# A change to a kernel

A Trainium2 kernel in Tile. Each change is traced through the code before it is run; then its result is given, and at the end why.

## The inputs

From the reference program:

~~~python
D_MODEL = 1024
BATCH = 1
SEQ = 1024
DEPTH = 1
HEAD_DIM = 64
MIX_WIDTH = D_MODEL
N_FOX_HEADS = MIX_WIDTH // (2 * HEAD_DIM)
N_SWA_HEADS = MIX_WIDTH // (2 * HEAD_DIM)
N_SWA_KV_HEADS = 2
SWA_GROUP = N_SWA_HEADS // N_SWA_KV_HEADS
WINDOW = 128
Q_BLOCK = 128
ROPE_THETA = 10000.0
N_MEM = 256
N_XATTN_HEADS = 4
XATTN_HEAD_DIM = D_MODEL // N_XATTN_HEADS
N_GROUPS = 4
EXPERTS_PER_GROUP = 8
N_EXPERTS = N_GROUPS * EXPERTS_PER_GROUP
TOP_K_IN_GROUP = 2
D_EXPERT = 512
ROW_BLOCK = 128
LN_EPS = 1e-5
FOX_W = N_FOX_HEADS * HEAD_DIM
SWA_Q_W = N_SWA_HEADS * HEAD_DIM
SWA_KV_W = N_SWA_KV_HEADS * HEAD_DIM
IN_SIZES = (FOX_W, FOX_W, FOX_W, N_FOX_HEADS, SWA_Q_W, SWA_KV_W, SWA_KV_W)
IN_PROJ_W = sum(IN_SIZES)
kernel_name = 'hybrid_fox_swa_sink_hmoe_deepnorm'
~~~

The reference program's inputs, by name, type and shape:

~~~text
x: float32 [1, 1024, 1024]
mem: float32 [1, 256, 1024]
positions: int32 [1, 1024]
w_in: float32 [1, 1024, 2312]
b_forget: float32 [1, 8]
sinks: float32 [1, 8]
w_mix_out: float32 [1, 1024, 1024]
ln_mix_g: float32 [1, 1024]
ln_mix_b: float32 [1, 1024]
w_xq: float32 [1, 1024, 1024]
w_xkv: float32 [1, 1024, 2048]
w_xout: float32 [1, 1024, 1024]
ln_x_g: float32 [1, 1024]
ln_x_b: float32 [1, 1024]
w_route_group: float32 [1, 1024, 4]
b_route_group: float32 [1, 4]
w_route_expert: float32 [1, 4, 1024, 8]
b_route_expert: float32 [1, 4, 8]
w_exp_gate: float32 [1, 32, 1024, 512]
w_exp_up: float32 [1, 32, 1024, 512]
w_exp_down: float32 [1, 32, 512, 1024]
ln_ffn_g: float32 [1, 1024]
ln_ffn_b: float32 [1, 1024]
~~~

## The kernel

This version passes the check below. Parts that the changes do not touch are left out, as marked.

~~~python
import math
from contextlib import ExitStack
import numpy as np
import concourse.bass as bass
import concourse.tile as tile
from concourse import mybir
from concourse._compat import with_exitstack
F32 = mybir.dt.float32
F32R = mybir.dt.float32r
BF16 = mybir.dt.bfloat16
I32 = mybir.dt.int32
U32 = mybir.dt.uint32
AF = mybir.ActivationFunctionType
OP = mybir.AluOpType
AX = mybir.AxisListType
P = 128
T = 1024
NT = T // P
D = 1024
ND = D // P
NEXP = 32
DE = 512
NEG = -1.0e30
ALPHA = 2.0 ** 0.25
EPS = 1e-5
SLOTS = 46
WSLOTS = 31
CAPE = 1024
FAR = 1 << 20
def f(ap):
    return ap.bitcast(F32)
def MANUAL(tc):
    return None
@with_exitstack
def layer(ctx, tc, xT, x, memT, pos, wqk, wv, wf, wsq, wskv, b_forget, sinks, w_out, g1, b1,
          wxkv, wxqT, wxo, g2, b2, wr, br, wgu, wd, g3, b3, invf, out, dbg=None):
    nc = tc.nc
    consts = ctx.enter_context(tc.tile_pool(name="consts", bufs=1))
    sm = ctx.enter_context(tc.tile_pool(name="small", bufs=2))
    ps = ctx.enter_context(tc.tile_pool(name="ps", bufs=1, space=bass.MemoryType.PSUM))
    dr = ctx.enter_context(tc.tile_pool(name="dr", bufs=1, space=bass.MemoryType.DRAM))
    pools = ExitStack()
    s4p = pools.enter_context(tc.tile_pool(name="s4", bufs=SLOTS))
# ... lines 44 to 46 left out
    def s4(name, shape=(P, 1024), dt=F32):
        return s4p.tile(list(shape), dt, tag="s4", name=name)
    def pw1(name, shape=(P, 512), dt=F32):
        return ps.tile(list(shape), dt, tag="w", name=name, bufs=4)
    def pS(name, shape=(P, 1024)):
        return ps.tile(list(shape), F32, tag="S", name=name, bufs=2)
    pav = pw1
    mm = nc.tensor.matmul
    def split(raw, hi, lo):
        nc.scalar.activation(hi, raw, AF.Copy)
        nc.vector.tensor_sub(lo, raw, f(hi))
    def mm3(o, ah, al, bh, bl, st, sp):
        mm(o, ah, bh, start=st, stop=False, skip_group_check=True)
        mm(o, ah, bl, start=False, stop=False, skip_group_check=True)
        mm(o, al, bh, start=False, stop=sp, skip_group_check=True)
    class Stream:
        def __init__(self, name, srcs, shape, ahead=2):
            self.name, self.srcs, self.shape, self.ahead = name, srcs, list(shape), ahead
            self.raw, self.hl = {}, {}
            self.nl = self.ns = 0
        def load(self, n):
            while self.nl < min(n, len(self.srcs)):
                r = s4(self.name + "r", self.shape)
                nc.sync.dma_start(r, self.srcs[self.nl])
                self.raw[self.nl] = r
                self.nl += 1
        def split(self, n):
            self.load(n)
            while self.ns < min(n, len(self.srcs)):
                hi, lo = s4(self.name + "h", self.shape, F32R), s4(self.name + "l", self.shape, F32R)
                split(self.raw.pop(self.ns), hi, lo)
                self.hl[self.ns] = (hi, lo)
                self.ns += 1
        def get(self, i, pre=1):
            self.split(i + 1)
            self.load(i + 1 + self.ahead)
            self.split(i + 1 + pre)
            return self.hl.pop(i)
    def weave(main, fill):
        for want in main:
            got = 0.0
            while got < want:
                c = next(fill, None)
                if c is None:
                    break
                got += c
    def drain(g):
        for _ in g:
            pass
    def bcast(name, src, pool=None, n=D):
        v_ = s4(name, (P, n)) if pool is None else pool.tile([P, n], F32, name=name)
        nc.gpsimd.dma_start(v_, bass.AP(tensor=src.tensor, offset=src.offset, ap=[[0, P], [1, n]]))
        return v_
    oT_d = dr.tile([NT, P, ND, P], F32, name="oT_d")
    h1_d = dr.tile([T, D], F32, name="h1_d")
    h2_d = dr.tile([T, D], F32, name="h2_d")
    c_d = dr.tile([8, T], F32, name="c_d")
    xr, kvr = [], []
    wf_sb = consts.tile([P, ND, 32], F32, name="wf_sb")
# ... lines 106 to 115 left out
    bf_sb = consts.tile([8, 1], F32, name="bf_sb")
    nc.gpsimd.dma_start(bf_sb, b_forget)
    jp = consts.tile([P, P], I32, name="jp")
    nc.gpsimd.iota(jp, pattern=[[1, P]], base=0, channel_multiplier=-1)
    identF = consts.tile([P, P], F32, name="identF")
    nc.vector.tensor_scalar(identF, jp, 0.0, None, op0=OP.is_equal)
    identR = consts.tile([P, P], F32R, name="identR")
    nc.vector.tensor_copy(identR, identF)
    identB = consts.tile([P, P], BF16, name="identB")
    nc.vector.tensor_copy(identB, identF)
    low = consts.tile([P, P], BF16, name="low")
    nc.vector.tensor_scalar(low, jp, 0.0, None, op0=OP.is_gt)
    onesB = consts.tile([P, P], BF16, name="onesB")
    nc.vector.memset(onesB, 1.0)
    maskW = consts.tile([P, 2, 256], BF16, name="maskW")
    mask0 = consts.tile([P, 2, 256], BF16, name="mask0")
# ... lines 132 to 136 left out
    causal = consts.tile([P, P], BF16, name="causal")
    nc.vector.tensor_scalar(causal, jp, 0.0, -NEG, op0=OP.is_gt, op1=OP.mult)
    sel = consts.tile([P, 8], F32, name="sel")
# ... lines 140 to 142 left out
    SQ = Stream("wsq", [wsq[2 * a:2 * a + 2].rearrange("k p c -> p k c") for a in range(4)], (P, 2, 512))
    WV = Stream("wv", [wv[h, 4 * a:4 * a + 4].rearrange("k p c -> p k c") for h in range(2) for a in range(2)],
                (P, 4, 256))
    QK = Stream("wqk", [wqk[i] for i in range(8)], (P, 8, P))
    WK = Stream("wk", [wxkv[c] for c in range(8)], (P, 8, P))
    WO = Stream("wo", [w_out[k] for k in range(ND)], (P, 1024))
    XQ = Stream("wxq", [wxqT[c] for c in range(8)], (P, 1024))
    WVm = Stream("wvm", [wxkv[8 + c] for c in range(8)], (P, 8, P))
    XO = Stream("wxo", [wxo[c] for c in range(8)], (P, 1024))
    ME = [Stream("mem", [memT[4 * a:4 * a + 4].rearrange("k p m -> p k m") for a in range(2)], (P, 4, 256))
          for _ in range(2)]
    KV = [pS("pkv", (P, 4, 256)) for _ in range(2)]
# ... lines 155 to 184 left out
    if True:
        rt = s4("rt", (P, 4, NT, 32))
        pi = consts.tile([P, NT], I32, name="pi")
        nc.gpsimd.dma_start(pi, pos)
        pf_ = consts.tile([P, NT], F32, name="pf_")
        nc.vector.tensor_copy(pf_, pi)
        iv = consts.tile([P, 32], F32, name="iv")
        nc.gpsimd.dma_start(iv, bass.AP(tensor=invf.tensor, offset=invf.offset, ap=[[0, P], [1, 32]]))
# ... lines 193 to 195 left out
        c1 = 6.28125
        c2_ = float(np.float32(np.round((2 * math.pi - c1) * 2.0 ** 21) / 2.0 ** 21))
        c3 = float(np.float32(2 * math.pi - c1 - c2_))
# ... lines 199 to 206 left out
        lim = 3.1415925
# ... lines 208 to 213 left out
    nsink = consts.tile([P, 8], F32, name="nsink")
    sinkB = consts.tile([P, 8], F32, name="sinkB")
    nc.gpsimd.dma_start(sinkB, bass.AP(tensor=sinks.tensor, offset=sinks.offset, ap=[[0, P], [1, 8]]))
# ... lines 217 to 219 left out
    KH = [s4("KH", dt=F32R) for _ in range(2)]
    KL = [s4("KL", dt=F32R) for _ in range(2)]
    Vs = s4("Vs", (P, NT, P))
    def rope_(o, z, n, t):
        t2 = s4("t2", (P, n, 2, 32))
        z4 = z.rearrange("p (h a d) -> p h a d", a=2, d=32)
        o4 = o.rearrange("p (h a d) -> p h a d", a=2, d=32)
        cb = cosT[:, t, None, :].to_broadcast([P, 2 * n, 32])
        sb = sinT[:, t, None, :].to_broadcast([P, n, 32])
        nc.vector.tensor_mul(o.rearrange("p (h d) -> p h d", d=32), z.rearrange("p (h d) -> p h d", d=32), cb)
        nc.vector.tensor_mul(t2[:, :, 0], z4[:, :, 1], sb)
        nc.vector.tensor_mul(t2[:, :, 1], z4[:, :, 0], sb)
        nc.gpsimd.tensor_sub(o4[:, :, 0], o4[:, :, 0], t2[:, :, 0])
        nc.gpsimd.tensor_add(o4[:, :, 1], o4[:, :, 1], t2[:, :, 1])
    def k_rope(t):
        src = KV[t // 4][:, t % 4]
        nc.scalar.activation(Vs[:, t, :], src[:, 128:256], AF.Copy)
        kt = sm.tile([P, P], F32, name="kt")
        rope_(kt, src[:, 0:128], 2, t)
        nk = sm.tile([P, 4, 2, 64], F32R, name="nk", tag="o2k")
        k3 = kt.rearrange("p (h d) -> p h d", d=64)
        for c in range(2):
            nc.scalar.activation(nk[:, 0:2, c], k3, AF.Copy)
            nc.vector.tensor_sub(nk[:, 2:4, c], k3, f(nk[:, 0:2, c]))
        return nk
    def k_flip(t, nk):
        ts = slice(t * P, t * P + P)
        nk2 = nk.rearrange("p h a d -> p h (a d)")
        pt = pw1("ptk", (P, 4, P), F32R)
        for a in range(4):
            nc.tensor.transpose(pt[:, a], nk2[:, a], identR)
        for g in range(2):
            nc.vector.tensor_copy(KH[g][:, ts], f(pt[:, g]))
            nc.scalar.activation(KL[g][:, ts], f(pt[:, 2 + g]), AF.Copy)
# ... lines 254 to 264 left out
        ns = s4("ns", (P, 8, 2, 64), F32R)
# ... lines 266 to 269 left out
    def q_flip(t):
        n2 = qst[t].rearrange("p h a d -> p h (a d)")
        qs_t = s4("qsw", (P, 8, P), F32R)
        for b in range(2):
            pt = pw1("ptq", (P, 4, P), F32R)
            for a in range(4):
                nc.tensor.transpose(pt[:, a], n2[:, 4 * b + a], identR)
            if b:
                nc.vector.tensor_copy(qs_t[:, 4:8], f(pt))
            else:
                nc.scalar.activation(qs_t[:, 0:4], f(pt), AF.Copy)
        qst[t] = qs_t
    V = {}
    def v_proj(half, t):
        if t % 4 == 0:
            V[half, t // 4] = s4("V", (P, 4, 256))
        pv = pw1("pv", (P, 256))
        ts = slice(t * P, t * P + P)
        for k in range(ND):
            h_, l_ = WV.hl[2 * half + k // 4]
            mm3(pv, xh[k][:, ts], xl[k][:, ts], h_[:, k % 4], l_[:, k % 4], k == 0, k == ND - 1)
            yield 328
        nc.scalar.activation(V[half, t // 4][:, t % 4], pv, AF.Copy)
    def swa_main():
        st = {}
        def score(t, g):
# ... lines 296 to 299 left out
            S = pS("Ss", (P, 4, 256))
# ... lines 301 to 308 left out
        def soft1(t, g):
            S = st[t, g]
            m_ = sm.tile([P, 4], F32, name="m_")
            nc.vector.tensor_reduce(m_, S, axis=AX.X, op=OP.max, negate=True)
            nc.vector.tensor_tensor(m_, m_, nsink[:, 4 * g:4 * g + 4], op=OP.min)
            es = sm.tile([P, 4], F32, name="es")
            nc.vector.tensor_sub(es, m_, nsink[:, 4 * g:4 * g + 4])
            nc.scalar.activation(es, es, AF.Exp)
            l_ = sm.tile([P, 4], F32, name="l_")
# ... lines 318 to 322 left out
        def soft2(t, g):
            p_, l_, es = st[t, g]
            nc.vector.tensor_add(l_, l_, es)
            nc.vector.reciprocal(l_, l_)
            for j in range(4):
                nc.vector.tensor_scalar(p_[:, j], p_[:, j], l_[:, j:j + 1], None, op0=OP.mult)
        def flip(t, g):
            p_ = st[t, g][0]
            pw = s4("ptw", (P, 2, 512))
            for kb in range(2 if t else 1):
                pt = pw1("ptp", (P, 4, P))
                for j in range(4):
                    nc.tensor.transpose(pt[:, j], p_[:, j, kb * P:kb * P + P], identF)
                if kb:
                    nc.vector.tensor_copy(pw[:, kb], pt.rearrange("p a b -> p (a b)"))
                else:
                    nc.scalar.activation(pw[:, kb], pt.rearrange("p a b -> p (a b)"), AF.Copy)
            st[t, g] = pw
        def value(t):
            av = pw1("avs")
            nk = 2 if t else 1
            for kb in range(nk):
                for g in range(2):
                    mm(av[64 * g:64 * g + 64, :], Vs[:, max(t - 1, 0) + kb, 64 * g:64 * g + 64],
                       st[t, g][:, kb], start=kb == 0, stop=kb == nk - 1, skip_group_check=True)
            o_ = sm.tile([P, 4, P], F32, name="osw", tag="o2k")
            nc.scalar.activation(o_.rearrange("p a b -> p (a b)"), av, AF.Copy)
            nc.gpsimd.dma_start(oT_d[t][:, 4:8, :], o_)
# ... lines 351 to 375 left out
    def fill1():
        for t in range(2, NT):
            yield from q_proj(t)
            yield from v_proj(0, t - 2)
        QK.load(2)
        yield from v_proj(0, 6)
        yield from v_proj(0, 7)
        WV.split(4)
        for t in range(NT):
            yield from v_proj(1, t)
            if t == 3:
                QK.split(1)
# ... lines 388 to 406 left out
    def fox_proj(p, res):
        QS = []
        hi, lo = QK.get(2 * p)
# ... lines 410 to 422 left out
        KS = [s4("KS", (P, T), F32R) for _ in range(2)]
        K2 = s4("K2", (P, T), F32R)
        hi, lo = QK.get(2 * p + 1)
# ... lines 426 to 436 left out
        CB = [bcast("cB", c_d[2 * p + h, :]) for h in range(2)]
        res.append((QS, KS, K2, CB))
    def fox_main(p, QS, KS, K2, CB, scale):
        st, PT = {}, {}
        def score(i, h):
# ... lines 442 to 444 left out
            S = pS("S")
# ... lines 446 to 455 left out
            m_ = sm.tile([P, 1], F32, name="fm")
# ... lines 457 to 459 left out
            l_ = sm.tile([P, 1], F32, name="fl")
            nc.scalar.activation(p_[:, 0:n], S[:, 0:n], AF.Exp, bias=m_, scale=-1.0, accum_out=l_)
            st[i, h] = (p_, l_)
        def soft2(i, h):
            n = (i + 1) * P
            p_, l_ = st[i, h]
            nc.vector.reciprocal(l_, l_)
            nc.vector.tensor_scalar(p_[:, 0:n], p_[:, 0:n], l_, None, op0=OP.mult)
        def flip(i, h):
            p_, _ = st.pop((i, h))
            for a in range((i + 4) // 4):
                if i % 2 == 0:
                    PT[i // 2, h, a] = s4("PT", (P, 4, 256))
                w = min(4, i + 1 - 4 * a)
                if (i // 2, h, a) not in PT:
                    PT[i // 2, h, a] = s4("PT", (P, 4, 256))
                pt = pw1("ptf", (P, 4, P))
                for j in range(w):
                    nc.tensor.transpose(pt[:, j], p_[:, (4 * a + j) * P:(4 * a + j + 1) * P], identF)
                dst = PT[i // 2, h, a][:, 0:w, (i % 2) * P:(i % 2) * P + P]
                if a == 0:
                    nc.scalar.activation(dst, pt[:, 0:w], AF.Copy)
                else:
                    nc.vector.tensor_copy(dst, pt[:, 0:w])
        def value(i2):
# ... lines 485 to 495 left out
            o_ = sm.tile([P, 2, P], F32, name="ofx", tag="o2k")
# ... lines 497 to 538 left out
    nhalf = consts.tile([P, 1], F32, name="nhalf")
    nc.vector.memset(nhalf, -0.5)
    def norm1(y, res_, o):
        nc.vector.scalar_tensor_tensor(o, res_, ALPHA, y, op0=OP.mult, op1=OP.add)
        st6 = sm.tile([P, 2, 6], F32, name="st6")
        for a in range(2):
            nc.vector.bn_stats(st6[:, a], o[:, a * 512:a * 512 + 512])
        mv = sm.tile([P, 2], F32, name="mv")
        nc.vector.bn_aggr(mv, st6)
        rs = sm.tile([P, 1], F32, name="rs")
        nc.gpsimd.tensor_scalar(rs, mv[:, 1:2], EPS, None, op0=OP.add)
        nc.gpsimd.tensor_tensor(rs, rs, nhalf, op=OP.pow)
        return mv, rs
    def norm2(t_, mv, rs, g, b, o):
        nc.vector.scalar_tensor_tensor(t_, t_, mv[:, 0:1], g, op0=OP.subtract, op1=OP.mult)
        nc.vector.scalar_tensor_tensor(o, t_, rs, b, op0=OP.mult, op1=OP.add)
# ... lines 555 to 557 left out
    def ld_o(t):
        if t < NT:
            raw_o[t] = s4("ot", (P, ND, P))
            nc.sync.dma_start(raw_o[t], oT_d[t])
    def ld_x(t):
        if t < NT:
            raw_x[t] = s4("xt")
            nc.sync.dma_start(raw_x[t], x[t * P:t * P + P, :])
    def sp_o(t):
        if t < NT:
            a, b = s4("oh", (P, ND, P), F32R), s4("ol", (P, ND, P), F32R)
            split(raw_o.pop(t), a, b)
            o_hl[t] = (a, b)
    h1T, h1s = {}, {}
    def h1_flip(t):
        h1 = h1s.pop(t)
        a_, b_ = s4("h1h", (P, ND, P), F32R), s4("h1l", (P, ND, P), F32R)
        for n in range(2):
            pt = pw1("pth", (P, 4, P))
            for j in range(4):
                nc.tensor.transpose(pt[:, j], h1[:, (4 * n + j) * P:(4 * n + j + 1) * P], identF)
            split(pt, a_[:, 4 * n:4 * n + 4], b_[:, 4 * n:4 * n + 4])
        h1T[t] = (a_, b_)
# ... lines 581 to 634 left out
    def x_flip(t):
        p8 = pxs.pop(t).rearrange("p a (c b) -> p (a c) b", b=P)
        th, tl = s4("Pxh", (P, 8, P), F32R), s4("Pxl", (P, 8, P), F32R)
        for n in range(2):
            pt = pw1("ptx", (P, 4, P))
            for j in range(4):
                nc.tensor.transpose(pt[:, j], p8[:, 4 * n + j], identF)
            split(pt, th[:, 4 * n:4 * n + 4], tl[:, 4 * n:4 * n + 4])
        pTx[t] = (th, tl)
    for t in range(NT):
        a_, b_ = h1T.pop(t)
        S = pS("Sx", (P, 4, 256))
# ... lines 647 to 653 left out
        m_ = sm.tile([P, 4], F32, name="xm")
        nc.vector.tensor_reduce(m_, S, axis=AX.X, op=OP.max)
        nc.vector.tensor_scalar(m_, m_, -0.0625, None, op0=OP.mult)
        p_ = s4("Px", (P, 4, 256))
        l_ = sm.tile([P, 4], F32, name="xl_")
# ... lines 659 to 705 left out
    wr_sb = consts.tile([P, ND, 36], F32, name="wr_sb")
    nc.gpsimd.dma_start(wr_sb, wr)
    brB = bcast("brB", br, consts, 36)
    logit = consts.tile([P, NT, 36], F32, name="logit")
    i36 = consts.tile([P, 36], I32, name="i36")
    nc.gpsimd.iota(i36, pattern=[[1, 36]], base=0, channel_multiplier=0)
    desc = consts.tile([P, 36], F32, name="desc")
    nc.vector.tensor_scalar(desc, i36, -1.0, 64.0, op0=OP.mult, op1=OP.add)
    base = consts.tile([P, 36], F32, name="base")
    nc.vector.tensor_scalar(base[:, 0:4], i36[:, 0:4], 1024.0, None, op0=OP.mult)
    nc.vector.tensor_scalar(base[:, 4:36], i36[:, 4:36], -4.0, 1024.0, op0=OP.add, op1=OP.mult)
    tok = consts.tile([P, NT], I32, name="tok")
    nc.gpsimd.iota(tok, pattern=[[P, NT]], base=0, channel_multiplier=1)
    M36 = consts.tile([P, NT, 36], BF16, name="M36")
    Mc = consts.tile([P, NT + 1, 36], BF16, name="Mc")
    nc.vector.memset(Mc[:, 0], 0.0)
    prow = consts.tile([P, NT, 8], I32, name="prow")
    nc.vector.memset(prow, 0)
    far = s4("far", (P, 512), I32)
    nc.vector.memset(far, FAR)
    y_d = dr.tile([2 * T, D], F32, name="y_d")
# ... lines 727 to 730 left out
    asg = consts.tile([P, NT, 2], I32, name="asg")
    for c in range(2):
        nc.gpsimd.iota(asg[:, :, c], pattern=[[2 * P, NT]], base=c, channel_multiplier=2)
    rec_d = dr.tile([NEXP * CAPE, 1], I32, name="rec_d")
    grec_d = dr.tile([4 * T, 8], I32, name="grec_d")
# ... lines 736 to 738 left out
    def first_max(v, m, n, nt, oh):
        dsc = desc[:, None, 0:n].to_broadcast([P, nt, n])
        nc.vector.tensor_tensor(oh, v, m[:, :, None].to_broadcast([P, nt, n]), op=OP.is_equal)
        nc.vector.tensor_mul(oh, oh, dsc)
        w_ = sm.tile([P, NT], F32, name="w_")
        nc.vector.tensor_reduce(w_[:, 0:nt], oh, axis=AX.X, op=OP.max)
        nc.vector.tensor_tensor(oh, oh, w_[:, 0:nt, None].to_broadcast([P, nt, n]), op=OP.is_equal)
    def route(t0, nt):
        ts = slice(t0, t0 + nt)
        lg = logit[:, ts, 0:4]
        q_ = sm.tile([P, nt, 8], F32, name="rq")
        mg, sg, e1, e2, dx, g1_, g2_ = [q_[:, :, i] for i in range(7)]
        ex = sm.tile([P, nt, 4], F32, name="rex")
        goh = sm.tile([P, nt, 4], F32, name="goh")
        nc.vector.tensor_reduce(mg, lg, axis=AX.X, op=OP.max)
        nc.vector.tensor_sub(ex, lg, mg[:, :, None].to_broadcast([P, nt, 4]))
        nc.scalar.activation(ex, ex, AF.Exp)
        nc.vector.tensor_reduce(sg, ex, axis=AX.X, op=OP.add)
        first_max(lg, mg, 4, nt, goh)
        big = sm.tile([P, nt, 4], F32, name="big")
        nc.vector.tensor_scalar(big, goh, -NEG, NEG, op0=OP.mult, op1=OP.add)
        el = sm.tile([P, nt, 32], F32, name="el")
        for t in range(nt):
# ... lines 762 to 764 left out
        oh1 = sm.tile([P, nt, 32], F32, name="oh1")
        oh2 = sm.tile([P, nt, 32], F32, name="oh2")
        nc.vector.tensor_reduce(e1, el, axis=AX.X, op=OP.max)
        first_max(el, e1, 32, nt, oh1)
        nc.vector.scalar_tensor_tensor(el, oh1, 2.0 * NEG, el, op0=OP.mult, op1=OP.add)
        nc.vector.tensor_reduce(e2, el, axis=AX.X, op=OP.max)
        first_max(el, e2, 32, nt, oh2)
        nc.vector.tensor_sub(dx, e2, e1)
        nc.scalar.activation(dx, dx, AF.Exp)
        nc.vector.scalar_tensor_tensor(sg, dx, 1.0, sg, op0=OP.add, op1=OP.mult)
        gates = prow[:, ts, 3:5].bitcast(F32)
        nc.vector.reciprocal(g1_, sg)
# ... lines 777 to 781 left out
        for t in range(nt):
            mm(pr[:, t], low, M36[:, t0 + t], start=True, stop=False)
            mm(pr[:, t], onesB, Mc[:, t0 + t], start=False, stop=True)
            nc.vector.tensor_add(Mc[:, t0 + t + 1], Mc[:, t0 + t], M36[:, t0 + t])
        rk = sm.tile([P, nt, 36], F32, name="rk")
        nc.vector.tensor_add(rk, pr, base[:, None, :].to_broadcast([P, nt, 36]))
        pw = sm.tile([P, nt, 3], F32, name="pw")
        nc.vector.tensor_mul(goh, goh, rk[:, :, 0:4])
        nc.vector.tensor_mul(oh1, oh1, rk[:, :, 4:36])
        nc.vector.tensor_mul(oh2, oh2, rk[:, :, 4:36])
        nc.vector.tensor_reduce(pw[:, :, 0], goh, axis=AX.X, op=OP.add)
        nc.vector.tensor_reduce(pw[:, :, 1], oh1, axis=AX.X, op=OP.add)
        nc.vector.tensor_reduce(pw[:, :, 2], oh2, axis=AX.X, op=OP.add)
        nc.vector.tensor_copy(prow[:, ts, 1:3], pw[:, :, 1:3])
        nc.vector.tensor_copy(prow[:, ts, 0], tok[:, ts])
        gp = sm.tile([P, NT], I32, name="gp")
        nc.vector.tensor_copy(gp[:, 0:nt], pw[:, :, 0])
        for t in range(nt):
            new = []
            for c in (1, 2):
                new.append(nc.gpsimd.indirect_dma_start(
                    out=rec_d, out_offset=bass.IndirectOffsetOnAxis(ap=prow[:, t0 + t, c:c + 1], axis=0),
                    in_=asg[:, t0 + t, c - 1:c], in_offset=None))
            new.append(nc.gpsimd.indirect_dma_start(
                out=grec_d, out_offset=bass.IndirectOffsetOnAxis(ap=gp[:, t:t + 1], axis=0),
                in_=prow[:, t0 + t, :], in_offset=None))
            for i_ in new:
                for j_ in scat:
                    tc.declare_no_dep(i_.ins, j_.ins, reason="distinct slots")
                scat.append(i_)
    WG = {}
    def ld_w(e, ks):
        if e < NEXP:
            for k in ks:
                w_ = wp.tile([P, 1024], F32, tag="w", name="wgu" if k < ND else "wd")
                nc.sync.dma_start(w_, wgu[e, k * P:k * P + P].rearrange("p a c -> p (a c)") if k < ND
                                  else wd[e, (k - ND) * P:(k - ND + 1) * P])
                WG[e, k] = w_
    h2s, hrs = {}, {}
    def ld_h1(t):
        if t < NT:
            hrs[t] = s4("hr")
            nc.sync.dma_start(hrs[t], h1_d[t * P:t * P + P, :])
    def h2_flip(t):
        h2 = h2s.pop(t)
        h2T = s4("h2T", (P, ND, P))
        for n in range(2):
            pt = pw1("pt2", (P, 4, P))
            for j in range(4):
                nc.tensor.transpose(pt[:, j], h2[:, (4 * n + j) * P:(4 * n + j + 1) * P], identF)
            nc.scalar.activation(h2T[:, 4 * n:4 * n + 4], pt, AF.Copy)
        return h2T
    def h2_route(t, h2T):
        pl = pw1("pl", (P, 36))
        for k in range(ND):
            mm(pl, h2T[:, k], wr_sb[:, k], start=k == 0, stop=k == ND - 1)
        nc.vector.tensor_add(logit[:, t], pl, brB)
        route(t, 1)
    ld_h1(0)
    for t in range(NT):
        th, tl = pTx.pop(t)
        py = pS("py2")
        ld_h1(t + 1)
        for k in range(8):
            for n in range(2):
                c = slice(n * 512, n * 512 + 512)
                mm3(py[:, c], th[:, k], tl[:, k], Bh[k][:, c], Bl[k][:, c], k == 0, k == 7)
            if k == 4 and t > 0:
                h2T = h2_flip(t - 1)
            if k == 6 and t > 0:
                h2_route(t - 1, h2T)
        h2 = s4("h2")
        mv, rs = norm1(py, hrs.pop(t), h2)
        norm2(h2, mv, rs, g2v, b2v, h2)
        nc.gpsimd.dma_start(h2_d[t * P:t * P + P, :], h2)
        h2s[t] = h2
    h2_route(NT - 1, h2_flip(NT - 1))
    if dbg == "h2":
        for t in range(NT):
            d_ = s4("d_")
            nc.sync.dma_start(d_, h2_d[t * P:t * P + P, :])
            nc.sync.dma_start(out[t * P:t * P + P, :], d_)
        return
    pools.close()
    m4p = ctx.enter_context(tc.tile_pool(name="m4", bufs=1, reuse_waits="tile"))
    def m4(name, tag, bufs, shape=(P, 1024), dt=F32):
        return m4p.tile(list(shape), dt, tag=tag, name=name, bufs=bufs)
    wp = ctx.enter_context(tc.tile_pool(name="wp", bufs=WSLOTS, reuse_waits="tile"))
    for e in range(3):
        ld_w(e, range(12))
    g3v, b3v = bcast("g3v", g3, m4p), bcast("b3v", b3, m4p)
    pc = pw1("pc", (P, 36))
    mm(pc, onesB, Mc[:, NT], start=True, stop=True)
    cnt = consts.tile([P, 36], I32, name="cnt")
    nc.vector.tensor_copy(cnt, pc)
    ri = m4("ri", "r0", 3, (NEXP, P), I32)
    nc.gpsimd.dma_start(ri, rec_d.rearrange("(e c) o -> e (c o)", e=NEXP)[:, 0:P])
    rs_ = m4("rs_", "r0", 3, (NEXP, P), I32)
    nc.vector.tensor_scalar(rs_, ri, 1, None, op0=OP.arith_shift_right)
    rf = m4("rf", "r0", 3, (NEXP, 3, P))
    nc.vector.tensor_copy(rf[:, 0], rs_)
    for u in range(2):
        for h in range(2):
            nc.vector.tensor_scalar(rf[:, 1 + u, 64 * h:64 * h + 64], ri[:, 64 * u:64 * u + 64],
                                    2.0, float(h), op0=OP.mult, op1=OP.add)
    pi_ = pw1("pi_", (P, 3, NEXP))
    for c in range(3):
        nc.tensor.transpose(pi_[:, c], rf[:, c], identF[0:NEXP, 0:NEXP])
    idx = consts.tile([P, 3, NEXP], I32, name="idx")
    nc.vector.tensor_copy(idx, pi_)
    half = consts.tile([P, 1], I32, name="half")
    nc.vector.memset(half[0:64], 0)
    nc.vector.memset(half[64:128], 1)
    y4 = y_d.rearrange("r (h c) -> (r h) c", h=2)
    ET = mybir.EngineType
    def gather(dst, src, ix, lim):
        return nc.gpsimd.indirect_dma_start(
            out=dst, out_offset=None, in_=src, in_offset=bass.IndirectOffsetOnAxis(ap=ix, axis=0),
            bounds_check=lim, oob_is_err=False)
    def xp_half(xg, xt_, n):
        pt = pw1("ptg", (P, 4, P))
        for j in range(4):
            nc.tensor.transpose(pt[:, j], xg[:, (4 * n + j) * P:(4 * n + j + 1) * P], identF)
        if n:
            nc.vector.tensor_copy(xt_[:, 4:8], pt)
        else:
            nc.scalar.activation(xt_[:, 0:4], pt, AF.Copy)
    def gateup(xt_, r0, e):
        pg = pw1("pg", (P, 2, 256))
        for k in range(ND):
            w_ = WG[e, k].rearrange("p (a c) -> p a c", a=2)
            for h in range(2):
                mm(pg[64 * h:64 * h + 64], xt_[:, k, r0:r0 + 64], w_[:, :, h * 256:h * 256 + 256],
                   start=k == 0, stop=k == ND - 1, skip_group_check=True)
        a_ = m4("a_", "a_", 3, (P, 256))
        nc.scalar.activation(a_, pg[:, 0], AF.Silu)
        nc.vector.tensor_mul(a_, a_, pg[:, 1])
        return a_
    def aflip(a_, tag="aT", bufs=3):
        pt = pw1("pta", (P, 2, P))
        for c in range(2):
            nc.tensor.transpose(pt[:, c], a_[:, c * P:c * P + P], identF)
        aT = m4("aT", tag, bufs, (P, 2, P))
        nc.vector.tensor_copy(aT, pt)
        return aT
    def down(aT, e, dst):
        py = pw1("pyd")
        for c in range(4):
            for h in range(2):
                mm(py[64 * h:64 * h + 64], aT[:, c % 2, 64 * (c // 2):64 * (c // 2) + 64],
                   WG[e, ND + c][:, h * 512:h * 512 + 512], start=c == 0, stop=c == 3, skip_group_check=True)
        y_ = m4("y_", "y_", 3, (P, 512))
        nc.scalar.activation(y_, py, AF.Copy)
        nc.gpsimd.indirect_dma_start(
            out=y4, out_offset=bass.IndirectOffsetOnAxis(ap=dst, axis=0), in_=y_, in_offset=None,
            bounds_check=4 * T - 1, oob_is_err=False)
    def combine(row):
        gr = sm.tile([P, 8], I32, name="gr")
        nc.gpsimd.dma_start(gr, grec_d[row, :])
        hh, r0, r1 = m4("hh", "r0", 3), m4("r0", "r0", 3), m4("r1", "r0", 3)
        gather(hh, h2_d, gr[:, 0:1], T - 1)
        for c, r_ in ((0, r0), (1, r1)):
            ia = sm.tile([P, 1], I32, name="ia")
            nc.vector.tensor_scalar(ia, gr[:, 0:1], 2.0, float(c), op0=OP.mult, op1=OP.add)
            gather(r_, y_d, ia, 2 * T - 1)
        gt = gr[:, 3:5].bitcast(F32)
        nc.vector.tensor_scalar(r0, r0, gt[:, 0:1], None, op0=OP.mult)
        nc.vector.scalar_tensor_tensor(r0, r1, gt[:, 1:2], r0, op0=OP.mult, op1=OP.add)
        mv, rs = norm1(r0, hh, r1)
        norm2(r1, mv, rs, g3v, b3v, hh)
        nc.gpsimd.indirect_dma_start(
            out=out, out_offset=bass.IndirectOffsetOnAxis(ap=gr[:, 0:1], axis=0),
            in_=hh, in_offset=None, bounds_check=T - 1, oob_is_err=False)
    def more(n_e, e, j):
        with tc.If(n_e > j):
            ix = sm.tile([P, 4], I32, name="ix")
            r0 = e * CAPE + j
            nc.gpsimd.dma_start(ix[:, 0:1], rec_d[r0:r0 + P, :])
            for u in range(2):
                for h in range(2):
                    nc.gpsimd.dma_start(ix[64 * h:64 * h + 64, 2 + u:3 + u],
                                        rec_d[r0 + 64 * u:r0 + 64 * u + 64, :])
            nc.vector.tensor_scalar(ix[:, 1:2], ix[:, 0:1], 1, None, op0=OP.arith_shift_right)
            iu = []
            for u in range(2):
                iu_ = sm.tile([P, 1], I32, name="iu")
                nc.vector.scalar_tensor_tensor(iu_, ix[:, 2 + u:3 + u], 2.0, half, op0=OP.mult, op1=OP.add)
                iu.append(iu_)
            xo, xo_ = m4("xo", "xo", 1), m4("xoT", "xoT", 1, (P, ND, P))
            gather(xo, h2_d, ix[:, 1:2], T - 1)
            xp_half(xo, xo_, 0)
            xp_half(xo, xo_, 1)
            for u in range(2):
                down(aflip(gateup(xo_, 64 * u, e), "aTo", 2), e, iu[u])
    def cmore(n_g, g, j):
        with tc.If(n_g > j):
            combine(slice(g * T + j, g * T + j + P))
    PEN, ACT_, DVE_, POOL = ET.PE, ET.Activation, ET.DVE, ET.Pool
    xgs, xts = {}, {}
    def ld_g(e):
        if e < NEXP:
            xgs[e] = m4("xg", "xg", 2)
            gather(xgs[e], h2_d, idx[:, 0, e:e + 1], T - 1)
    ctx.enter_context(tc.manual_schedule())
    ld_g(0)
    ld_g(1)
    xts[0] = m4("xgT", "xgT", 2, (P, ND, P))
    xp_half(xgs[0], xts[0], 0)
    xp_half(xgs[0], xts[0], 1)
    for e in range(NEXP):
        ld_g(e + 2)
        a0 = gateup(xts[e], 0, e)
        n_e = nc.values_load(cnt[0:1, 4 + e:5 + e], engines=[PEN, ACT_, DVE_, POOL], min_val=0, max_val=T)
        if e + 1 < NEXP:
            xts[e + 1] = m4("xgT", "xgT", 2, (P, ND, P))
            xp_half(xgs[e + 1], xts[e + 1], 0)
        aT0 = aflip(a0)
        if e + 1 < NEXP:
            xp_half(xgs[e + 1], xts[e + 1], 1)
        with tc.If(n_e > 64) as c_:
            a1 = gateup(xts[e], 64, e)
            down(aT0, e, idx[:, 1, e:e + 1])
            down(aflip(a1), e, idx[:, 2, e:e + 1])
            more(n_e, e, P)
            with tc.If(n_e > 2 * P):
                for j in range(2 * P, T, P):
                    more(n_e, e, j)
        with c_.Else():
            down(aT0, e, idx[:, 1, e:e + 1])
        ld_w(e + 3, range(12))
        if e % 8 == 7:
            g = e // 8
            combine(slice(g * T, g * T + P))
            n_g = nc.values_load(cnt[0:1, g:g + 1], engines=[ACT_, DVE_, POOL], min_val=0, max_val=T)
            with tc.If(n_g > P):
                for j in range(P, T, P):
                    cmore(n_g, g, j)
_INVF = (10000.0 ** (-np.arange(32, dtype=np.float64) / 32)).astype(np.float32)
def layout(i):
    a = lambda v: np.ascontiguousarray(np.asarray(v))
    w_in = a(i["w_in"])[0]
    x = a(i["x"])[0]
    wqk = np.stack([w_in[:, o + p * 128:o + p * 128 + 128].reshape(8, 128, 128).transpose(1, 0, 2)
                    for p in range(4) for o in (0, 512)])
    wf = w_in[:, 1536:1544].reshape(8, 128, 8).transpose(1, 0, 2)
    kvq = a(i["w_xkv"])[0].reshape(8, 128, 16, 128).transpose(2, 1, 0, 3)
    wo = a(i["w_mix_out"])[0]
    rows = [wo[:512]]
    for j in range(4):
        for g in range(2):
            r = 512 + (g * 4 + j) * 64
            rows.append(wo[r:r + 64])
    wo = np.concatenate(rows).reshape(8, 128, 1024)
    wre = a(i["w_route_expert"])[0]
    wr = np.concatenate([a(i["w_route_group"])[0], wre.transpose(1, 0, 2).reshape(1024, 32)], axis=1)
    br = np.concatenate([a(i["b_route_group"])[0], a(i["b_route_expert"])[0].reshape(32)])
    wgu = np.stack([a(i["w_exp_gate"])[0], a(i["w_exp_up"])[0]], axis=2)
    return {
        "xT": x.T.reshape(8, 128, 1024), "x": x, "memT": a(i["mem"])[0].T.reshape(8, 128, 256),
        "pos": a(i["positions"])[0].reshape(8, 128).T, "wqk": wqk,
        "wv": w_in[:, 1024:1536].reshape(8, 128, 2, 256).transpose(2, 0, 1, 3), "wf": wf,
        "wsq": w_in[:, 1544:2056].reshape(8, 128, 512), "wskv": w_in[:, 2056:2312].reshape(8, 128, 256),
        "b_forget": a(i["b_forget"])[0][:, None], "sinks": a(i["sinks"])[0], "w_out": wo,
        "g1": a(i["ln_mix_g"])[0], "b1": a(i["ln_mix_b"])[0], "wxkv": kvq,
        "wxqT": a(i["w_xq"])[0].T.reshape(8, 128, 1024), "wxo": a(i["w_xout"])[0].reshape(8, 128, 1024),
        "g2": a(i["ln_x_g"])[0], "b2": a(i["ln_x_b"])[0], "wr": wr.reshape(8, 128, 36).transpose(1, 0, 2),
        "br": br, "wgu": wgu, "wd": a(i["w_exp_down"])[0],
        "g3": a(i["ln_ffn_g"])[0], "b3": a(i["ln_ffn_b"])[0], "invf": _INVF,
    }
def kernel(**inputs):
    import concourse.bacc as _bacc
    import concourse.tile as _tile
    from concourse import mybir as _mybir
    from concourse.bass_utils import run_bass_kernel_spmd as _run
    nc = _bacc.Bacc("TRN2", target_bir_lowering=False, num_devices=1)
    arrays, args = {}, []
    for name, v in layout(inputs).items():
        v = np.ascontiguousarray(v)
        arrays[f"in_{name}_dram"] = v
        args.append(nc.dram_tensor(f"in_{name}_dram", v.shape, _mybir.dt.from_np(v.dtype), kind="ExternalInput").ap())
    out = nc.dram_tensor("out_0_dram", (1024, 1024), _mybir.dt.float32, kind="ExternalOutput").ap()
    with _tile.TileContext(nc) as tc:
        layer(tc, *args, out)
    r = _run(nc, [arrays], core_ids=[0])
    return r.results[0]["out_0_dram"].reshape(1, 1024, 1024)
~~~

## The check

Each version is built for the chip and then run in the instruction-level simulator with its race detector on. The run must end, and the outputs must be finite and agree with the reference within bounds. A version can fail by a data race, a semaphore race, a deadlock, NaN or inf, wrong values, a read of memory that it has not written, or a refusal by the build. The simulator fills memory that was never written with NaN and refuses most reads of bytes that still belong to an earlier tile. Tile gives a tile its slot at its first write; tiles of one tag take their slots in the order in which the code first writes them, while other ready work may be reordered; a deadlock over slots is found when the kernel is built.

## Change 1, to the kernel above

~~~diff
--- before.py
+++ after.py
@@ -874,76 +874,120 @@
     mm(pc, onesB, Mc[:, NT], start=True, stop=True)
     cnt = consts.tile([P, 36], I32, name="cnt")
     nc.vector.tensor_copy(cnt, pc)
-    ri = m4("ri", "r0", 3, (NEXP, P), I32)
-    nc.gpsimd.dma_start(ri, rec_d.rearrange("(e c) o -> e (c o)", e=NEXP)[:, 0:P])
-    rs_ = m4("rs_", "r0", 3, (NEXP, P), I32)
+    NK = 11
+    ri = m4("ri", "r0", 3, (NEXP, 2 * P), I32)
+    nc.gpsimd.dma_start(ri, rec_d.rearrange("(e c) o -> e (c o)", e=NEXP)[:, 0:2 * P])
+    rs_ = m4("rs_", "r0", 3, (NEXP, 2 * P), I32)
+    rf = m4("rf", "xg", 2, (NEXP, 8, P))
+    rf2 = m4("rf2", "xg", 2, (NEXP, 8, P))
+    kinds = {}
+    def kcol(key):
+        n = kinds[key] = len(kinds)
+        return rf[:, n] if n < 8 else rf2[:, n - 8]
     nc.vector.tensor_scalar(rs_, ri, 1, None, op0=OP.arith_shift_right)
-    rf = m4("rf", "r0", 3, (NEXP, 3, P))
-    nc.vector.tensor_copy(rf[:, 0], rs_)
-    for u in range(2):
+    for r0, n in ((0, 64), (64, 64), (P, P)):
+        k_ = kcol(("t", r0))
+        nc.vector.tensor_copy(k_[:, 0:n], rs_[:, r0:r0 + n])
+        if n < P:
+            nc.gpsimd.memset(k_[:, n:P], 0.0)
+    for r0 in (0, 64, P, P + 64):
+        k_ = kcol(("A", r0))
         for h in range(2):
-            nc.vector.tensor_scalar(rf[:, 1 + u, 64 * h:64 * h + 64], ri[:, 64 * u:64 * u + 64],
-                                    2.0, float(h), op0=OP.mult, op1=OP.add)
-    pi_ = pw1("pi_", (P, 3, NEXP))
-    for c in range(3):
-        nc.tensor.transpose(pi_[:, c], rf[:, c], identF[0:NEXP, 0:NEXP])
-    idx = consts.tile([P, 3, NEXP], I32, name="idx")
+            nc.vector.tensor_scalar(k_[:, 64 * h:64 * h + 64], ri[:, r0:r0 + 64], 2.0, float(h),
+                                    op0=OP.mult, op1=OP.add)
+    for r0 in (0, 64, P, P + 64):
+        k_ = kcol(("B", r0))
+        for h in range(4):
+            nc.gpsimd.tensor_scalar(k_[:, 32 * h:32 * h + 32], ri[:, r0:r0 + 32], 4.0, float(h),
+                                    op0=OP.mult, op1=OP.add)
+    assert len(kinds) == NK
+    pi_ = pw1("pi_", (P, NK, NEXP))
+    for c in range(NK):
+        nc.tensor.transpose(pi_[:, c], rf[:, c] if c < 8 else rf2[:, c - 8], identF[0:NEXP, 0:NEXP])
+    idx = consts.tile([P, NK, NEXP], I32, name="idx")
     nc.vector.tensor_copy(idx, pi_)
+    def ix(key, e):
+        return idx[:, kinds[key], e:e + 1]
     half = consts.tile([P, 1], I32, name="half")
     nc.vector.memset(half[0:64], 0)
     nc.vector.memset(half[64:128], 1)
-    y4 = y_d.rearrange("r (h c) -> (r h) c", h=2)
+    y2 = y_d.rearrange("r (h c) -> (r h) c", h=2)
+    y4 = y_d.rearrange("r (h c) -> (r h) c", h=4)
     ET = mybir.EngineType
-    def gather(dst, src, ix, lim):
+    def gather(dst, src, ix_, lim):
         return nc.gpsimd.indirect_dma_start(
-            out=dst, out_offset=None, in_=src, in_offset=bass.IndirectOffsetOnAxis(ap=ix, axis=0),
+            out=dst, out_offset=None, in_=src, in_offset=bass.IndirectOffsetOnAxis(ap=ix_, axis=0),
             bounds_check=lim, oob_is_err=False)
-    def xp_half(xg, xt_, n):
-        pt = pw1("ptg", (P, 4, P))
+    def xp(xg, xt_, r0, n, part):
+        rows = slice(r0, r0 + n)
+        pt = pw1("ptg", (P, 4, n))
         for j in range(4):
-            nc.tensor.transpose(pt[:, j], xg[:, (4 * n + j) * P:(4 * n + j + 1) * P], identF)
-        if n:
-            nc.vector.tensor_copy(xt_[:, 4:8], pt)
+            c = 4 * part + j
+            nc.tensor.transpose(pt[:, j], xg[rows, c * P:c * P + P], identF[rows, rows])
+        dst = xt_[:, 4 * part:4 * part + 4, rows]
+        if part:
+            nc.vector.tensor_copy(dst, pt)
         else:
-            nc.scalar.activation(xt_[:, 0:4], pt, AF.Copy)
-    def gateup(xt_, r0, e):
-        pg = pw1("pg", (P, 2, 256))
-        for k in range(ND):
-            w_ = WG[e, k].rearrange("p (a c) -> p a c", a=2)
-            for h in range(2):
-                mm(pg[64 * h:64 * h + 64], xt_[:, k, r0:r0 + 64], w_[:, :, h * 256:h * 256 + 256],
-                   start=k == 0, stop=k == ND - 1, skip_group_check=True)
-        a_ = m4("a_", "a_", 3, (P, 256))
-        nc.scalar.activation(a_, pg[:, 0], AF.Silu)
-        nc.vector.tensor_mul(a_, a_, pg[:, 1])
-        return a_
-    def aflip(a_, tag="aT", bufs=3):
-        pt = pw1("pta", (P, 2, P))
-        for c in range(2):
-            nc.tensor.transpose(pt[:, c], a_[:, c * P:c * P + P], identF)
-        aT = m4("aT", tag, bufs, (P, 2, P))
-        nc.vector.tensor_copy(aT, pt)
-        return aT
-    def down(aT, e, dst):
-        py = pw1("pyd")
-        for c in range(4):
-            for h in range(2):
-                mm(py[64 * h:64 * h + 64], aT[:, c % 2, 64 * (c // 2):64 * (c // 2) + 64],
-                   WG[e, ND + c][:, h * 512:h * 512 + 512], start=c == 0, stop=c == 3, skip_group_check=True)
-        y_ = m4("y_", "y_", 3, (P, 512))
-        nc.scalar.activation(y_, py, AF.Copy)
-        nc.gpsimd.indirect_dma_start(
-            out=y4, out_offset=bass.IndirectOffsetOnAxis(ap=dst, axis=0), in_=y_, in_offset=None,
-            bounds_check=4 * T - 1, oob_is_err=False)
-    def combine(row):
+            nc.scalar.activation(dst, pt, AF.Copy)
+    class Unit:
+        def __init__(self, R, e, dst, far=False):
+            self.R, self.e, self.dst, self.far = R, e, dst, far
+        def gateup(self, xt_, r0):
+            R, e = self.R, self.e
+            n = P // R
+            w = DE // n
+            pg = pS("pg", (P, 2, w))
+            for k in range(ND):
+                w_ = WG[e, k].rearrange("p (a c) -> p a c", a=2)
+                for h in range(n):
+                    mm(pg[R * h:R * h + R], xt_[:, k, r0:r0 + R], w_[:, :, h * w:h * w + w],
+                       start=k == 0, stop=k == ND - 1, skip_group_check=True)
+            a_ = m4("a_", "a_", 3, (P, w))
+            nc.scalar.activation(a_, pg[:, 0], AF.Silu)
+            nc.vector.tensor_mul(a_, a_, pg[:, 1])
+            self.a = a_
+        def flip(self):
+            nb = 2 if self.R == 64 else 1
+            pt = pw1("pta", (P, nb, P))
+            for c in range(nb):
+                nc.tensor.transpose(pt[:, c], self.a[:, c * P:c * P + P], identF)
+            self.aT = m4("aT", "aTo" if self.far else "aT", 2 if self.far else 3, (P, nb, P))
+            nc.vector.tensor_copy(self.aT, pt)
+        def down(self):
+            R, e = self.R, self.e
+            n = P // R
+            w = D // n
+            py = pw1("pyd", (P, w))
+            for c in range(4):
+                lt = self.aT[:, c % 2, 64 * (c // 2):64 * (c // 2) + 64] if R == 64 else \
+                    self.aT[:, 0, 32 * c:32 * c + 32]
+                for h in range(n):
+                    mm(py[R * h:R * h + R], lt, WG[e, ND + c][:, h * w:h * w + w],
+                       start=c == 0, stop=c == 3, skip_group_check=True)
+            y_ = m4("y_", "y_", 3, (P, w))
+            nc.scalar.activation(y_, py, AF.Copy)
+            nc.gpsimd.indirect_dma_start(
+                out=y2 if R == 64 else y4, out_offset=bass.IndirectOffsetOnAxis(ap=self.dst, axis=0),
+                in_=y_, in_offset=None, bounds_check=2 * T * n - 1, oob_is_err=False)
+        def rest(self):
+            self.flip()
+            self.down()
+    PEN, ACT_, DVE_, POOL = ET.PE, ET.Activation, ET.DVE, ET.Pool
+    EW = [PEN, ACT_, DVE_, POOL]
+    cb = {}
+    def comb_load(g, j):
         gr = sm.tile([P, 8], I32, name="gr")
-        nc.gpsimd.dma_start(gr, grec_d[row, :])
+        r0_ = g * T + j * P
+        nc.gpsimd.dma_start(gr, grec_d[r0_:r0_ + P, :])
         hh, r0, r1 = m4("hh", "r0", 3), m4("r0", "r0", 3), m4("r1", "r0", 3)
         gather(hh, h2_d, gr[:, 0:1], T - 1)
         for c, r_ in ((0, r0), (1, r1)):
             ia = sm.tile([P, 1], I32, name="ia")
-            nc.vector.tensor_scalar(ia, gr[:, 0:1], 2.0, float(c), op0=OP.mult, op1=OP.add)
+            nc.gpsimd.tensor_scalar(ia, gr[:, 0:1], 2.0, float(c), op0=OP.mult, op1=OP.add)
             gather(r_, y_d, ia, 2 * T - 1)
+        cb[g, j] = (gr, hh, r0, r1)
+    def comb_math(g, j):
+        gr, hh, r0, r1 = cb.pop((g, j))
         gt = gr[:, 3:5].bitcast(F32)
         nc.vector.tensor_scalar(r0, r0, gt[:, 0:1], None, op0=OP.mult)
         nc.vector.scalar_tensor_tensor(r0, r1, gt[:, 1:2], r0, op0=OP.mult, op1=OP.add)
@@ -952,70 +996,123 @@
         nc.gpsimd.indirect_dma_start(
             out=out, out_offset=bass.IndirectOffsetOnAxis(ap=gr[:, 0:1], axis=0),
             in_=hh, in_offset=None, bounds_check=T - 1, oob_is_err=False)
-    def more(n_e, e, j):
-        with tc.If(n_e > j):
-            ix = sm.tile([P, 4], I32, name="ix")
-            r0 = e * CAPE + j
-            nc.gpsimd.dma_start(ix[:, 0:1], rec_d[r0:r0 + P, :])
+    def when(cond, fn, *a):
+        if cond is None:
+            fn(*a)
+        else:
+            with tc.If(cond):
+                fn(*a)
+    def blocks(e, n_e, j, xo):
+        if j > 1:
+            iw = sm.tile([P, 4], I32, name="iw")
+            r0 = e * CAPE + j * P
+            nc.gpsimd.dma_start(iw[:, 0:1], rec_d[r0:r0 + P, :])
             for u in range(2):
                 for h in range(2):
-                    nc.gpsimd.dma_start(ix[64 * h:64 * h + 64, 2 + u:3 + u],
+                    nc.gpsimd.dma_start(iw[64 * h:64 * h + 64, 2 + u:3 + u],
                                         rec_d[r0 + 64 * u:r0 + 64 * u + 64, :])
-            nc.vector.tensor_scalar(ix[:, 1:2], ix[:, 0:1], 1, None, op0=OP.arith_shift_right)
+            nc.vector.tensor_scalar(iw[:, 1:2], iw[:, 0:1], 1, None, op0=OP.arith_shift_right)
             iu = []
             for u in range(2):
                 iu_ = sm.tile([P, 1], I32, name="iu")
-                nc.vector.scalar_tensor_tensor(iu_, ix[:, 2 + u:3 + u], 2.0, half, op0=OP.mult, op1=OP.add)
+                nc.vector.scalar_tensor_tensor(iu_, iw[:, 2 + u:3 + u], 2.0, half, op0=OP.mult, op1=OP.add)
                 iu.append(iu_)
-            xo, xo_ = m4("xo", "xo", 1), m4("xoT", "xoT", 1, (P, ND, P))
-            gather(xo, h2_d, ix[:, 1:2], T - 1)
-            xp_half(xo, xo_, 0)
-            xp_half(xo, xo_, 1)
-            for u in range(2):
-                down(aflip(gateup(xo_, 64 * u, e), "aTo", 2), e, iu[u])
-    def cmore(n_g, g, j):
-        with tc.If(n_g > j):
-            combine(slice(g * T + j, g * T + j + P))
-    PEN, ACT_, DVE_, POOL = ET.PE, ET.Activation, ET.DVE, ET.Pool
-    xgs, xts = {}, {}
+            gather(xo, h2_d, iw[:, 1:2], T - 1)
+        else:
+            iu = [ix(("A", j * P + 64 * u), e) for u in range(2)]
+        xo_ = m4("xoT", "xoT", 1, (P, ND, P))
+        for part in range(2):
+            xp(xo, xo_, 0, P, part)
+        def run(u, R, dst):
+            un = Unit(R, e, dst, True)
+            un.gateup(xo_, 64 * u)
+            un.rest()
+        for u in range(2):
+            lo = j * P + 64 * u
+            if j > 1:
+                with tc.If(n_e > lo):
+                    run(u, 64, iu[u])
+            else:
+                with tc.If(n_e > lo + 32) as c2:
+                    run(u, 64, iu[u])
+                with c2.Else():
+                    with tc.If(n_e > lo):
+                        run(u, 32, ix(("B", lo), e))
+    xgs, xts, ns = {}, {}, {}
     def ld_g(e):
         if e < NEXP:
+            ns[e] = nc.values_load(cnt[0:1, 4 + e:5 + e], engines=EW, min_val=0, max_val=T)
             xgs[e] = m4("xg", "xg", 2)
-            gather(xgs[e], h2_d, idx[:, 0, e:e + 1], T - 1)
+            gather(xgs[e][0:64], h2_d, idx[0:64, kinds["t", 0], e:e + 1], T - 1)
+            with tc.If(ns[e] > 64):
+                gather(xgs[e][64:128], h2_d, idx[0:64, kinds["t", 64], e:e + 1], T - 1)
+    def nxt(e, part):
+        if e < NEXP:
+            xp(xgs[e], xts[e], 0, 64, part)
     ctx.enter_context(tc.manual_schedule())
     ld_g(0)
     ld_g(1)
     xts[0] = m4("xgT", "xgT", 2, (P, ND, P))
-    xp_half(xgs[0], xts[0], 0)
-    xp_half(xgs[0], xts[0], 1)
+    nxt(0, 0)
+    nxt(0, 1)
     for e in range(NEXP):
-        ld_g(e + 2)
-        a0 = gateup(xts[e], 0, e)
-        n_e = nc.values_load(cnt[0:1, 4 + e:5 + e], engines=[PEN, ACT_, DVE_, POOL], min_val=0, max_val=T)
+        n_e = ns[e]
         if e + 1 < NEXP:
             xts[e + 1] = m4("xgT", "xgT", 2, (P, ND, P))
-            xp_half(xgs[e + 1], xts[e + 1], 0)
-        aT0 = aflip(a0)
-        if e + 1 < NEXP:
-            xp_half(xgs[e + 1], xts[e + 1], 1)
-        with tc.If(n_e > 64) as c_:
-            a1 = gateup(xts[e], 64, e)
-            down(aT0, e, idx[:, 1, e:e + 1])
-            down(aflip(a1), e, idx[:, 2, e:e + 1])
-            more(n_e, e, P)
-            with tc.If(n_e > 2 * P):
-                for j in range(2 * P, T, P):
-                    more(n_e, e, j)
-        with c_.Else():
-            down(aT0, e, idx[:, 1, e:e + 1])
+        xo = m4("xo", "xo", 1)
+        with tc.If(n_e > P):
+            gather(xo, h2_d, ix(("t", P), e), T - 1)
+        with tc.If(n_e > 32) as c1:
+            u0 = Unit(64, e, ix(("A", 0), e))
+            u0.gateup(xts[e], 0)
+            nxt(e + 1, 0)
+            u0.flip()
+            nxt(e + 1, 1)
+            with tc.If(n_e > 64) as c2:
+                for part in range(2):
+                    xp(xgs[e], xts[e], 64, 64, part)
+                u0.down()
+                with tc.If(n_e > 96) as c3:
+                    u1 = Unit(64, e, ix(("A", 64), e))
+                    u1.gateup(xts[e], 64)
+                    u1.rest()
+                    with tc.If(n_e > P):
+                        blocks(e, n_e, 1, xo)
+                    with tc.If(n_e > 2 * P):
+                        for j in range(2, T // P):
+                            with tc.If(n_e > j * P):
+                                blocks(e, n_e, j, xo)
+                with c3.Else():
+                    u1 = Unit(32, e, ix(("B", 64), e))
+                    u1.gateup(xts[e], 64)
+                    u1.rest()
+            with c2.Else():
+                u0.down()
+        with c1.Else():
+            u0 = Unit(32, e, ix(("B", 0), e))
+            u0.gateup(xts[e], 0)
+            nxt(e + 1, 0)
+            u0.flip()
+            nxt(e + 1, 1)
+            u0.down()
         ld_w(e + 3, range(12))
-        if e % 8 == 7:
-            g = e // 8
-            combine(slice(g * T, g * T + P))
-            n_g = nc.values_load(cnt[0:1, g:g + 1], engines=[ACT_, DVE_, POOL], min_val=0, max_val=T)
-            with tc.If(n_g > P):
-                for j in range(P, T, P):
-                    cmore(n_g, g, j)
+        ld_g(e + 2)
+        if e >= 8:
+            g, j = e // 8 - 1, e % 8
+            if j == 0:
+                n_g = nc.values_load(cnt[0:1, g:g + 1], engines=[DVE_, POOL], min_val=0, max_val=T)
+            if j > 0:
+                when(n_g > (j - 1) * P, comb_math, g, j - 1)
+            when(n_g > j * P, comb_load, g, j)
+            if j == 7:
+                when(n_g > j * P, comb_math, g, j)
+    g = 3
+    n_g = nc.values_load(cnt[0:1, g:g + 1], engines=[DVE_, POOL], min_val=0, max_val=T)
+    for j in range(8):
+        when(n_g > j * P, comb_load, g, j)
+        if j > 0:
+            when(n_g > (j - 1) * P, comb_math, g, j - 1)
+    when(n_g > 7 * P, comb_math, g, 7)
 _INVF = (10000.0 ** (-np.arange(32, dtype=np.float64) / 32)).astype(np.float32)
 def layout(i):
     a = lambda v: np.ascontiguousarray(np.asarray(v))
~~~

### Trace

1. Hunks in order.
 a. Index building: `ri`, `rs_` grow to (32,256) in tag "r0"; `rf`, `rf2` (32,8,128) go to tag "xg"; `pi_` and `idx` grow from 3 to 11 kinds; `kinds`, `ix` are new.
 b. `y2` (rows of 512) and `y4` (rows of 256) view `y_d`.
 c. `xp` replaces `xp_half`, moving n rows at offset r0.
 d. `Unit` with R = 64 or 32 replaces `gateup`/`aflip`/`down`; `pg` moves from PSUM tag "w" to "S".
 e. `combine` becomes `comb_load` and `comb_math`, tiles passed through `cb`, tag "r0" with 3 bufs.
 f. `blocks` replaces `more`; `xo` is gathered ahead.
 g. `ld_g` gathers two halves, the upper one inside an If, and moves to the end of the trip.
 h. The expert loop becomes nested Ifs; combines of group g are spread over the next eight trips; a tail loop serves g = 3.

2. Are the index kinds written and numbered rightly? `kcol` numbers t0, t64, t128 as 0 to 2, A as 3 to 6, B as 7 to 10. Kind 7 is `rf[:, 7]`; 8 to 10 are `rf2[:, 0]` to `rf2[:, 2]`. For t0 and t64, columns 64:128 are covered by `nc.gpsimd.memset(k_[:, n:P], 0.0)`; A covers 2×64 columns and B 4×32. The largest value is 4·2^20+3, below 2^24, so fp32 is exact. `pi_` takes 11·32·4 = 1408 bytes, inside one 2 KiB bank. `rf`/`rf2` are 4096 bytes, the size of an `xg` tile. The initialisation of columns 128:256 of `rec_d` falls in lines 736 to 738, left out; nothing is concluded from them.

3. Space: `idx` goes from 384 to 1408 bytes. Printed consts, rounded to 32 bytes each: wf 1024, jp and two identities 1536, three bf16 squares 768, two masks 2048, causal 256, wr and logit 2304, M36 576, Mc 672, prow 256, idx 1408 and about 1280 of small ones, 12128 in all. The printed "small" tiles come to 3808 bytes times 2 = 7616. With 46·4096 = 188416 the total is 208160, against about 208 KiB. Printed tiles fit; consts on left-out lines cannot be added.

4. `Unit` with R = 64: n = 2, w = 256. `pg[64h:64h+64]` is (64,2,256), 512 fp32, one bank. Row 64h+i holds expert columns 256h..; block c of `aT` is `[:, c % 2, 64*(c//2)...]`, the expert rows 128c.. that `WG[e, 8 + c]` carries. The output `w` = 512, row 2a+h of `y2`, bound 4T−1. Consistent.

5. R = 32: n = 4, w = 128. Four output groups start at 0, 32, 64, 96, each its own quadrant, so each `start` clears only its own bits, as the Trainium skill's PSUM page states for the zero region. The flip is one 128×128 transpose; `aT[:, 0, 32c:32c+32]` is expert rows 128c.. . `y_` is (128,256), destination 4a+h in `y4`, bound 8T−1 = 8191, which matches 2048·4 rows. This agrees too.

6. Transposes in `xp` for rows 64:128: input partitions 64..127, identity `identF[64:128, 64:128]`, out (128,64). Both operands start at partition 64, a legal row group. The upper rows of `xgs[e]` are written under `ns[e] > 64` and read only under `n_e > 64`, the same register value; no read without its write.

7. Expert counts by hand. n_e = 20: the c1 Else, R = 32 over rows 0..31. n_e = 50: R = 64. n_e = 80: R = 64, then R = 32 on rows 64..95 with kind B,64. n_e = 150: `blocks(…, 1, xo)`, lo = 128, 150 > 160 false, so R = 32 with B,128; lo = 192 nothing. n_e = 300: j = 2 re-gathers `xo` through `iw`. All keys exist. Each of the c1 branches calls `nxt(e + 1, 0)` and `nxt(e + 1, 1)`, so `xts[e+1]` is filled either way. How the builder treats a slot first written in one of two branches is not shown; no verdict rests on it.

8. Slots of "xg": `rf`, `rf2`, then trips 0, 1; trip e's tile has its last reader (`xp(xgs[e], xts[e], 64, 64, part)`) before `ld_g(e + 2)`. Two slots suffice. "xgT" has two: e and e+1. "S" has two and holds one `pg` at a time per unit. The first loads need no third slot.

9. Slots of "r0" (3 bufs): `hh, r0, r1 = m4("hh", "r0", 3), m4("r0", "r0", 3), m4("r1", "r0", 3)`. Each `comb_load` first writes three tiles, the whole tag. They stay live until `comb_math` of the same (g, j), which reads and writes them and ends with Pool's scatter of `hh`. Before the loop `ri` and `rs_` are finished with.
 In the expert loop at e = 8: j = 0, load (0,0). At e = 9: `when(n_g > (j - 1) * P, comb_math, g, j - 1)` comes first, math (0,0), then load (0,1). A middle trip e = 20: math (1,3), then load (1,4). At e = 23: math (1,6), load (1,7), math (1,7). At e = 31: math (2,6), load (2,7), math (2,7), leaving the tag empty. This part never needs more than 3.

10. The tail loop has the other order:
 `when(n_g > j * P, comb_load, g, j)`
 `if j > 0: when(n_g > (j - 1) * P, comb_math, g, j - 1)`.
 j = 0: load (3,0) takes slots 0, 1, 2. j = 1: load (3,1) comes first; its gather into `hh` is that tile's first write and needs a fourth slot. The three holders are released only after math (3,0), whose code follows load (3,1).
 Can math (3,0) be moved ahead? `ctx.enter_context(tc.manual_schedule())` is in force since before the expert loop, which leaves the written order; besides, each `tc.If` is scheduled as one unit, so part of load (3,1) cannot run around math (3,0). Does the runtime condition help? No: slots are assigned at build for the traced code, whether or not n_g exceeds 128. Does `reuse_waits="tile"` help? It would still have load (3,1) wait for a slot of (3,0), and math (3,0), which holds the last accesses of all three tiles, is written behind load (3,1). A cycle results either way.

11. Remaining places. `gr` has two "small" slots; load (3,1) would be the second holder, within bounds, and `ia` too. `comb_math` uses only Vector and Pool, matching `engines=[DVE_, POOL]`. `nc.gpsimd.tensor_scalar` for `ia` touches only SBUF, so the rule against Pool in PSUM is not met. Group order is right: group g's last expert is 8g+7 and its first load is at trip 8g+8, or for g = 3 in the tail loop, after those scatters.

12. Weighing: index arithmetic, PSUM placement and the expert branches trace clean. The slot shortage in tag "r0" at load (3,1) is met on every schedule and independent of the data, since it is a matter of the traced order. The forecast is a deadlock found at build over the three "r0" slots in the g = 3 tail loop. Residual doubt lies with branch-local first writes and the left-out lines.

Verdict before the run: it deadlocks (chance of passing: 5 in 100).

### Result

The version deadlocked.

~~~text
DeadlockException: Deadlock detected!
Tile hh_46603 (needed by I-46600, BassTileConditionalBlock from kernel.py::1003) is waiting for a slot of tag 'r0' of pool 'm4' (bufs=3); all of that tag's slots are held by hh_46584, r0_46585, r1_46586.
If the tiles on a line above must be live at the same time, raise bufs= for their tag or give some of them another tag.
  line 1160, in kernel: with _tile.TileContext(nc) as tc:
~~~

## Trying a fix

Step 10 found it: `hh_46603` is the `hh` of load (3,1), and `hh_46584`, `r0_46585`, `r1_46586` are load (3,0)'s tiles, all three bufs of "r0". The repair tried here puts math (3,0) before load (3,1); the expert loop already has that order, so only the tail loop changes.

~~~diff
--- before.py
+++ after.py
@@ -1110,7 +1110,7 @@
     n_g = nc.values_load(cnt[0:1, g:g + 1], engines=[DVE_, POOL], min_val=0, max_val=T)
     for j in range(8):
-        when(n_g > j * P, comb_load, g, j)
         if j > 0:
             when(n_g > (j - 1) * P, comb_math, g, j - 1)
+        when(n_g > j * P, comb_load, g, j)
     when(n_g > 7 * P, comb_math, g, 7)
 _INVF = (10000.0 ** (-np.arange(32, dtype=np.float64) / 32)).astype(np.float32)
~~~

Each tail load now follows the math of the load before it, so at most three "r0" tiles are live, and the last math empties the tag. No tile, byte or register is added. The doubt lies in what the deadlock may have hidden: the larger `idx` against left-out constants, tiles first written inside an If, and the new 32-row units, none of which has yet run in the simulator. Chance of passing: 75 in 100.

The patched version passed the check.

The pass confirms that math (3,j−1) written ahead of load (3,j) removes the slot cycle, and that space, build and values hold for the check's inputs; the patched version was not run on a chip. The patch cures the fault. It gives up the tail's written overlap, in which the next load stood ahead of the previous math. The run does not show which count branches the inputs took.

## Why change 1 failed

The rule comes from the message: with bufs=3 and three live tiles, a fourth tile waits, and here the release that it waits for is written after it. Slots go by the traced code, whatever n_g is at run time. Before the change `combine` used the same allocation line but loaded and finished a block in one call, so no second set of three tiles was started while one was still in use.

On a chip. The build stops while the instructions are being ordered, so no program exists and nothing reaches a chip.

The trace in hindsight. The forecast was right. Step 10 decided it, and step 9 supplied the contrast with the expert loop; its trips recount correctly: e = 20 gives math (1,3), then load (1,4). The remarks in step 10 on `manual_schedule` and `reuse_waits="tile"` were inferences about the builder; the message confirms the slot wait but not those details. Steps 2 and 3 left lines 736 to 738 and unseen consts open, and step 7 left branch-local first writes open. The patched version, which differs only in the order of the tail loop, settles these for the check. The trace named no second fault, and the run showed none.

To carry over. When a load/compute pair is split so that the next load is written before the previous compute, count the tag's slots for two sets of live tiles, and do so separately for every loop that calls the pair, the closing loop included.
